# Two-layer modulated transformer step with retention, sink attention and convolutional FFN

A Trainium2 kernel in Tile, and a series of changes to it. Each change is traced through the code, then its result is given.

The kernel streams tiled weights from HBM, splits each 8-tile piece into float32r high and low parts on ScalarE and VectorE, and forms three matmul products per tile in PSUM. A Python event list interleaves these pieces with modulation matmuls (`modq`, `mod`), VectorE dot products and normalization steps. Attention and retention heads are generators in `side`; `step_side` advances them at the middle and the end of pieces, and their results go to `ytile` pairs that the `out` pieces read. The FFN's convolution and gating run as delayed `ffn_pair` steps through `run_later`. Semaphores and slots are derived from code order: each tag has a fixed number of slots, and a read is ordered after the writes that precede it in the code.

## The inputs

The reference program's inputs, by name, type and shape:

~~~text
x_prompt: float32 [1, 128, 2048]
x_sample: float32 [1, 128, 2048]
cache_k: float32 [1, 2, 2, 128, 128]
cache_v: float32 [1, 2, 2, 128, 128]
state_ret: float32 [1, 2, 2, 8, 128, 128]
c: float32 [1, 2048]
c_ctx: float32 [2048]
w_mod: float32 [2, 2048, 12288]
b_mod: float32 [2, 12288]
w_in: float32 [2, 2048, 5632]
w_out: float32 [2, 2048, 2048]
ret_log_decay: float32 [2, 2, 8]
ret_gn: float32 [2, 1024]
att_sink: float32 [2, 8]
w_up: float32 [2, 2048, 11264]
conv_w: float32 [2, 3, 11264]
conv_b: float32 [2, 11264]
w_down: float32 [2, 5632, 2048]
final_gain: float32 [2048]
~~~

## The kernel

This version passes the check below.

~~~python
from collections import deque
from contextlib import ExitStack
import concourse.bass as bass
import concourse.tile as tile
from concourse import mybir
from concourse._compat import with_exitstack
F32 = mybir.dt.float32
F32R = mybir.dt.float32r
BF16 = mybir.dt.bfloat16
AF = mybir.ActivationFunctionType
ALU = mybir.AluOpType
AX = mybir.AxisListType
P = 128
D = 2048
KC = D // P
DEPTH = 2
NH = 8
FF = 5632
FC = FF // P
EPS = 1e-6
SCALE = 128 ** -0.5
PIECE = 8
UNIT = 8
MUNIT = 16
LOOK = 3
RAWB = 5
MODB = 3
THIRDS = ((0, 16), (16, 16), (32, 12))
_C = {}
_n = 0
for _name, _w in (("ident", 128), ("bmod", DEPTH * 96), ("perm", 128), ("cos", 128), ("sin", 128), ("diff", 128),
                  ("idx", 4), ("convw", DEPTH * 3 * 2 * FC),
                  ("convb", DEPTH * 2 * FC), ("gn", DEPTH * NH), ("gain", KC), ("sink", DEPTH * NH),
                  ("lgd", DEPTH * 2 * NH)):
    _C[_name] = (_n, _w)
    _n += _w
NCST = _n
WIDE = 8
WNAME = {"kv": "w_in", "q": "w_in", "ret": "w_in", "out": "w_out", "up": "w_up", "down": "w_down"}
def build_work():
    groups, items = [], []
    def add(kind, l, ns, kcs, **kw):
        groups.append(dict(kind=kind, l=l, ns=ns, kcs=kcs, key=f"{WNAME[kind]}{l}", parts=1, **kw))
        return len(groups) - 1
    def item(gi, kcs, part=0, major=0):
        order = [(i, kc) for kc in kcs[:major] for i in range(4)]
        order += [(i, kc) for i in range(4) for kc in kcs[major:]]
        items.append(dict(g=gi, order=order, part=part))
    def duo(ga, gb):
        order = [(i, kc) for kc in full[:12] for i in range(8)]
        order += [(i + k, kc) for i in range(0, 8, 2) for k in range(2) for kc in full[12:]]
        items.append(dict(g=ga, gb=gb, order=order, part=0))
    full = list(range(KC))
    mix = list(range(8, 16)) + list(range(8))
    for l in range(DEPTH):
        heads = [add("kv", l, [40, 41, 42, 43], full)]
        heads += [add("q", l, [32 + 4 * g + i for i in range(4)], full, g=g) for g in range(2)]
        heads += [add("ret", l, [h, 8 + h, 16 + h, 24 + h], full, h=h) for h in range(NH)]
        if l == 0:
            for q in range(3):
                for gi in heads[:WIDE]:
                    groups[gi]["parts"] = 4
                    item(gi, full[4 * q:4 * q + 4], q)
            for i in (0, 1, 2, 8, 3, 4, 9, 5, 6, 7, 10):
                item(heads[i], full[12:] if i < WIDE else full, 3 if i < WIDE else 0)
        else:
            duo(heads[0], heads[1])
            for gi in heads[2:]:
                item(gi, full)
        for j in range(4):
            item(add("out", l, [4 * j + i for i in range(4)], mix), mix, major=12 if j == 0 else 0)
        for t, (c0, nc_) in enumerate(THIRDS):
            for c in range(c0, c0 + nc_, 2):
                gi = add("up", l, [c, FC + c, c + 1, FC + c + 1], full, c=c, c0=c0)
                if c == 2:
                    duo(gi - 1, gi)
                elif c > 2:
                    item(gi, full)
            kcs = list(range(nc_))
            for j in range(4):
                gi = add("down", l, [4 * j + i for i in range(4)], kcs, c0=c0, last=t == len(THIRDS) - 1)
                item(gi, kcs, major=nc_ - 4 if j == 0 else 0)
    pieces, units, length = [], [], {}
    for it in items:
        g = groups[it["g"]]
        key = g["key"]
        for a in range(0, len(it["order"]), PIECE):
            if not units or units[-1]["key"] != key or units[-1]["n"] == UNIT:
                if units:
                    pieces[-1]["lastp"] = True
                units.append(dict(key=key, n=0, off=length.get(key, 0), tiles=[]))
            u = units[-1]
            tiles = it["order"][a:a + PIECE]
            pieces.append(dict(u=len(units) - 1, a=u["n"], it=it, first=a == 0, tiles=tiles, lastp=False))
            base = g.get("c0", 0) if g["kind"] == "down" else 0
            ns = g["ns"] + (groups[it["gb"]]["ns"] if "gb" in it else [])
            u["tiles"] += [(base + kc, ns[n]) for n, kc in tiles]
            u["n"] += PIECE
            length[key] = length.get(key, 0) + PIECE
    pieces[-1]["lastp"] = True
    return groups, items, pieces, units, length
MU = KC * KC // MUNIT
PESEQ = [(0, 2), (0, 3)]
QSTART = [(0, 1 - i // 2, b) for b in range(4) for i in (0, 2)]
QMID = [(1, 2, 1), (1, 2, 2), (1, 2, 3)]
QNORM = {("up", 0): (0, 5, 0), ("kv", 1): (1, 2, 0), ("up", 1): (1, 5, 0)}
QSEQ = QSTART + QMID + list(QNORM.values())
DVESEQ = [(l, v, u) for l, v, n in ((0, 4, 0), (0, 5, 4), (1, 1, 0), (1, 0, 0), (1, 4, 0), (1, 3, 0), (1, 5, 4))
          for u in range(n, KC)]
DSHARE = {"kv": 0.38, "q": 0.38, "ret": 0.38, "out": 0.42, "up": 0.36, "down": 0.42}
@with_exitstack
def body(ctx: ExitStack, tc: tile.TileContext, io):
    nc = tc.nc
    groups, items, pieces, units, _ = build_work()
    events = []
    mods = [("mod", (l, v, u)) for l, v in PESEQ for u in range(MU)]
    mods += [("modq", (*q, h)) for q in QMID for h in range(MU // 4)]
    dots = [(*d, k) for d in DVESEQ for k in range(2)]
    issued = [0, 0]
    gstart = {}
    for j, p in enumerate(pieces):
        g = groups[p["it"]["g"]]
        gstart.setdefault((g["kind"], g["l"]), j)
    def mod_event():
        if issued[0] < len(mods):
            events.append(mods[issued[0]])
            issued[0] += 1
    def dot_event():
        if issued[1] < len(dots):
            l, v, u, k = dots[issued[1]]
            events.append(("dot", (l, v, u, k)))
            if (u, k) == (KC - 1, 1):
                events.append(("dend", (l, v)))
            issued[1] += 1
    ahead = 3 * 2 * WIDE
    knots = [(ahead, 0), (gstart["up", 0] - 6, 2 * MU), (gstart["kv", 1] + 16, 2 * MU),
             (gstart["out", 1] - 2, 11 * MU // 4)]
    def quota(j, knots):
        if j <= knots[0][0]:
            return 0
        for (a, x), (b, y) in zip(knots, knots[1:]):
            if j <= b:
                return x + (y - x) * (j - a) // (b - a)
        return knots[-1][1]
    first_use = {0: "kv", 1: "kv", 2: "out", 3: "up", 4: "up", 5: "down"}
    due = [gstart[first_use[v], l] - 6 for l, v, u, k in dots]
    room = [0.0] * len(pieces)
    for j, p in enumerate(pieces):
        g = groups[p["it"]["g"]]
        ends = any(gstart[k] - 6 < j <= gstart[k] + 12 for k in QNORM)
        if j >= ahead and not ends:
            room[j] = DSHARE[g["kind"]] if j >= gstart["out", 0] else 0.3
    plan, credit, nd = [0] * len(pieces), 0.0, 0
    for j in range(len(pieces)):
        while nd < len(dots) and due[nd] <= j:
            plan[j], nd = plan[j] + 1, nd + 1
        rate = max([sum(x <= d for x in due[nd:]) / max(sum(room[j:d]), 0.1) for d in sorted(set(due[nd:]))], default=0)
        credit = min(credit + room[j] * rate, 2.0)
        if room[j] and nd < len(dots) and (nd % 2 or credit >= 1):
            plan[j], credit, nd = 1, credit - 1, nd + 1
        if j + 1 < len(pieces) and room[j] and not room[j + 1] and nd % 2:
            plan[j], nd = plan[j] + 1, nd + 1
    def startup(b, i):
        for h in range(MU // 8):
            events.append(("modq", (0, 1 - i // 2, b, MU // 8 * (i % 2) + h)))
    for i in range(4):
        startup(0, i)
        if i == 1:
            events.append(("norm1", None))
        if i == 2:
            events.append(("norm2", None))
    events.append(("hu", (0, 0, range(0, 4))))
    events.append(("fin", None))
    events.append(("presplit", 1))
    events.append(("h", (0, 0, range(0, 4))))
    events.append(("presplit", LOOK))
    events.append(("tables", 0))
    nq = 2 * WIDE
    for j, p in enumerate(pieces):
        g = groups[p["it"]["g"]]
        kind, l = g["kind"], g["l"]
        if "gb" in p["it"] and p["first"]:
            w = 0 if kind == "kv" else 1
            start = j
            q = QNORM[kind, l]
            events.append(("modq", (*q, 1)))
            events.append(("norm1", None))
            for h in range(2, 4):
                events.append(("modq", (*q, h)))
            events.append(("norm2", None))
            for k in range(2):
                events.append(("h", (l, w, range(k, k + 1))))
            chunks = deque(range(2, KC))
        for (k, n), q in QNORM.items():
            if j == gstart[k, n] - 4:
                events.append(("modq", (*q, 0)))
        hs = []
        if "gb" in p["it"]:
            if (j - start) % 3 != 2:
                for _ in range(2):
                    if chunks:
                        hs.append(chunks.popleft())
            if hs:
                hs = (l, w, hs)
        events.append(("piece", (j, hs)))
        if j < 3 * nq:
            q, i = divmod(j, nq)
            if i in (0, 4, 7, 10):
                startup(q + 1, (0, 4, 7, 10).index(i))
            if i == 11:
                events.append(("fin", None))
            if i in (11, 13):
                events.append(("h2", (0, 0, 4 * q + i - 7)))
        elif issued[0] + 1 < quota(j, knots):
            mod_event()
            mod_event()
        for _ in range(plan[j]):
            dot_event()
    events.append(("norm1", None))
    events.append(("norm2", None))
    loads = {"main": [("main", i) for i in range(len(units))], "mod": []}
    def need(key):
        if key not in loads["mod"]:
            loads["mod"].append(key)
    for ev, arg in events:
        if ev in ("mod", "modq"):
            need((ev, arg))
        elif ev == "dot":
            need(("dot", arg[:3]))
    one = ctx.enter_context(tc.tile_pool(name="one", bufs=1))
    wp = ctx.enter_context(tc.tile_pool(name="wp", bufs=RAWB))
    vp = ctx.enter_context(tc.tile_pool(name="vp", bufs=MODB))
    sp_ = ctx.enter_context(tc.tile_pool(name="split", bufs=LOOK + 1))
    gp = ctx.enter_context(tc.tile_pool(name="grp", bufs=11))
    tp = ctx.enter_context(tc.tile_pool(name="tmp", bufs=1))
    ps_m = ctx.enter_context(tc.tile_pool(name="ps_m", bufs=5, space=bass.MemoryType.PSUM))
    ps_x = ctx.enter_context(tc.tile_pool(name="ps_x", bufs=2, space=bass.MemoryType.PSUM))
    ps_d = ctx.enter_context(tc.tile_pool(name="ps_d", bufs=1, space=bass.MemoryType.PSUM))
    cst = one.tile([P, NCST], F32, name="cst")
    xT = one.tile([P, KC, 256], F32, name="xT")
    hT = one.tile([P, KC, 512], F32R, name="hT")
    sc = one.tile([P, 2 * KC + 30], F32, name="sc")
    ones = one.tile([P, P], F32, name="ones")
    mean = one.tile([P, 1], F32, name="mean")
    mhalf = one.tile([P, 2], F32, name="mhalf")
    acc = one.tile([P, 2, D], F32, name="cbc")
    hua = one.tile([P, 4, 256], F32, name="hua")
    ssq = one.tile([P, 256], F32, name="ssq")
    rb = one.tile([P, 256], F32, name="rb")
    KT = one.tile([P, 2, 3, P], F32, name="KT")
    vtok = one.tile([P, 3, 2, P], F32, name="vtok")
    Dt = one.tile([P, NH, P], F32, name="Dt")
    dec = one.tile([P, 4, NH], F32, name="dec")
    def C(name, lo=0, n=None):
        o, w = _C[name]
        n = w - lo if n is None else n
        return cst[:, o + lo:o + lo + n]
    ident = C("ident")
    def aux():
        return ps_x.tile([P, 512], F32, tag="x", name="aux")
    modT = {}
    raw, nload, held = {}, {"main": 0, "mod": 0}, {"main": 0, "mod": 0}
    def pump():
        while nload["mod"] < len(loads["mod"]) and held["mod"] < MODB:
            key = loads["mod"][nload["mod"]]
            t = vp.tile([P, MUNIT * P], F32, tag="vec", name="vec")
            src = io["w_" + key[0]]
            if key[0] == "dot":
                at = (DVESEQ.index(key[1]),)
            else:
                at = ((PESEQ if key[0] == "mod" else QSEQ).index(key[1][:-1]), key[1][-1])
            for i in at:
                src = src[i]
            nc.sync.dma_start(t, src)
            raw[key] = t
            nload["mod"] += 1
            held["mod"] += 1
        while nload["main"] < len(units) and held["main"] < RAWB and nload["mod"] >= MU // 2:
            i = nload["main"]
            u = units[i]
            n = u["n"] * P
            t = wp.tile([P, UNIT * P], F32, tag="raw", name="raw")
            src = io[u["key"]][u["off"] * P * P:(u["off"] + u["n"]) * P * P]
            nc.sync.dma_start(t[:, :n], src.rearrange("(p f) -> p f", p=P))
            raw["main", i] = t
            nload["main"] += 1
            held["main"] += 1
    def done(key):
        held["main" if key[0] == "main" else "mod"] -= 1
        del raw[key]
        pump()
    md = [None]
    for l in range(DEPTH):
        modT[l] = one.tile([P, 6, KC, 2], F32, tag="modT", name="modT", bufs=2)
    def new_mod():
        md[0] = ps_d.tile([P, 512], F32, name="md")
    def close_mod(ps, l, v, b=None):
        mod_fin()
        ev = tp.tile([P, 512], F32, tag="t2", name="mev", bufs=4)
        nc.scalar.copy(ev, ps)
        def fin(ps):
            if b is None:
                dst = modT[l][:, v, :, :]
                bias = C("bmod", l * 96 + v * KC, KC).rearrange("p (j c) -> p c j", j=4)
                nc.vector.tensor_tensor(dst.rearrange("p (j c) s -> p c j s", j=4),
                                        ps.rearrange("p (c j s) -> p c j s", c=4, j=4)[:, :, :, 0:2],
                                        bias.unsqueeze(3).to_broadcast([P, 4, 4, 2]), op=ALU.add)
            else:
                dst = modT[l][:, v, 4 * b:4 * b + 4, :]
                nc.vector.tensor_reduce(dst, ps.rearrange("p (c j s) -> p c s j", c=4, j=4)[:, :, 0:2, :], axis=AX.X,
                                        op=ALU.add)
                bias = C("bmod", l * 96 + v * KC + 4 * b, 4)
                nc.vector.tensor_tensor(dst, dst, bias.unsqueeze(2).to_broadcast([P, 4, 2]), op=ALU.add)
            if v in (1, 4):
                nc.vector.tensor_scalar_add(dst, dst, 1.0)
        pend.append((fin, ev))
    def emit_modq(l, v, b, h):
        key = ("modq", (l, v, b, h))
        t = raw[key]
        if h == 0:
            new_mod()
        nk = 4 * KC // MU
        for i in range(nk):
            kc = nk * h + i
            j = kc % 4
            nc.tensor.matmul(md[0][32 * j:32 * j + 32, :], sc[:, 2 * kc:2 * kc + 32], t[:, 512 * i:512 * i + 512],
                             start=kc < 4, stop=kc >= 12)
        done(key)
        if h == MU // 4 - 1:
            close_mod(md[0], l, v, b)
    def emit_mod(l, v, u):
        key = ("mod", (l, v, u))
        t = raw[key]
        if u == 0:
            new_mod()
        for j in range(4):
            nc.tensor.matmul(md[0][32 * j:32 * j + 32, :], sc[:, 2 * u:2 * u + 32], t[:, 512 * j:512 * j + 512],
                             start=u == 0, stop=u == MU - 1)
        done(key)
        if u == MU - 1:
            close_mod(md[0], l, v)
    def emit_dot(l, v, u, k):
        key = ("dot", (l, v, u))
        nc.vector.scalar_tensor_tensor(hua.rearrange("p c t -> p (c t)").bitcast(BF16), raw[key], 1.0, acc[:, k, :],
                                       op0=ALU.mult, op1=ALU.mult, accum_out=modT[l][:, v, u, k:k + 1])
        if k == 1:
            done(key)
    def end_dots(l, v):
        u = min(d[2] for d in DVESEQ if d[:2] == (l, v))
        dst = modT[l][:, v, u:, :]
        bias = C("bmod", l * 96 + v * KC + u, KC - u)
        nc.vector.tensor_tensor(dst, dst, bias.unsqueeze(2).to_broadcast([P, KC - u, 2]), op=ALU.add)
        if v in (1, 4):
            nc.vector.tensor_scalar_add(dst, dst, 1.0)
    def cond_task():
        nc.scalar.dma_start(acc, io["cb"])
        for _ in range(4):
            yield
        for k in range(2):
            for i in range(2):
                c = acc[:, k, 1024 * i:1024 * i + 1024]
                nc.scalar.activation(c, c, AF.Silu)
            yield
    pend = []
    def mod_fin():
        if not pend:
            return
        fin, ev = pend.pop()
        ps = aux()
        for i in range(4):
            nc.tensor.transpose(ps[:, P * i:P * i + P], ev[:, P * i:P * i + P], ident)
        fin(ps)
    side = deque()
    def step_side():
        mod_fin()
        while side:
            t = side[0]
            if len(side) > 1 and t[1] and side[1][1] and t[2] > side[1][2] + 3:
                t = side[1]
            try:
                next(t[0])
                t[2] += 1
                return
            except StopIteration:
                side.remove(t)
    def add_side(task, twin=False):
        side.append([task, twin, 0])
    hi_t, lo_t = {}, {}
    nsplit = [0]
    def split_upto(n):
        while nsplit[0] < min(n, len(pieces)):
            j = nsplit[0]
            p = pieces[j]
            key = ("main", p["u"])
            r = raw[key][:, p["a"] * P:(p["a"] + PIECE) * P]
            hi = sp_.tile([P, PIECE * P], F32R, tag="hi", name="hi")
            lo = sp_.tile([P, PIECE * P], F32R, tag="lo", name="lo")
            nc.scalar.copy(hi, r)
            nc.vector.tensor_tensor(lo, r, hi.bitcast(F32), op=ALU.subtract)
            hi_t[j], lo_t[j] = hi, lo
            if p["lastp"]:
                done(key)
            nsplit[0] += 1
    def square(kc):
        x = xT[:, kc, :]
        if kc == 0:
            nc.scalar.activation(ssq, x, AF.Square)
        else:
            t = tp.tile([P, 256], F32, tag="t1", name="sq", bufs=3)
            nc.scalar.activation(t, x, AF.Square)
            if kc == KC - 1:
                diag[0] = t
            else:
                nc.vector.tensor_tensor(ssq, ssq, t, op=ALU.add)
    def chunks(t):
        return t.rearrange("p s (k t) -> p (s k) t", t=256)
    def square_out(kc):
        square(kc)
        nc.scalar.activation(chunks(acc)[:, kc, :], xT[:, kc, :], AF.Copy, scale=C("gain", kc, 1))
    def once(f, *args):
        f(*args)
        yield
    diag = [None]
    def norm1():
        ps = aux()
        for s in range(2):
            for t in (ssq, diag[0]):
                nc.tensor.matmul(ps[:, s:s + 1], t[:, P * s:P * s + P], mean, start=t is ssq, stop=t is not ssq)
        ms = tp.tile([P, 2], F32, tag="ms", name="ms")
        nc.vector.tensor_scalar_add(ms, ps[:, 0:2], EPS)
        rs = tp.tile([P, 2], F32, tag="rs", name="rs")
        nc.gpsimd.tensor_tensor(rs, ms, mhalf, op=ALU.pow)
        dg = tp.tile([P, 256], F32, tag="t1", name="dg", bufs=3)
        nc.vector.tensor_scalar_mul(dg[:, 0:P], ident, rs[:, 0:1])
        nc.scalar.activation(dg[:, P:256], ident, AF.Copy, scale=rs[:, 1:2])
        diag[0] = dg
    def norm2():
        ps = aux()
        nc.tensor.matmul(ps[:, 0:256], ones, diag[0], start=True, stop=True)
        nc.scalar.copy(rb, ps[:, 0:256])
        return ps
    hu = {}
    def emit_hu(l, w, kcs, ahead=True):
        m = modT[l]
        for kc in kcs:
            if ahead:
                u = hua[:, kc % 4, :]
            else:
                u = tp.tile([P, 256], F32, tag="t1", name="hu", bufs=3)
            hu[kc] = u
            for s in range(2):
                a = slice(P * s, P * s + P)
                nc.vector.scalar_tensor_tensor(u[:, a], xT[:, kc, a], m[:, 3 * w + 1, kc, s:s + 1], rb[:, a],
                                               op0=ALU.mult, op1=ALU.mult)
    def emit_h2(l, w, kc, between=lambda: None):
        m = modT[l]
        t = tp.tile([P, 2, 256], F32, tag="t2", name="ht", bufs=4)
        nc.vector.tensor_tensor(t, xT[:, kc:kc + 2, :], rb.unsqueeze(1).to_broadcast([P, 2, 256]), op=ALU.mult)
        between()
        for i in range(2):
            for s in range(2):
                a = slice(P * s, P * s + P)
                nc.scalar.activation(t[:, i, a], t[:, i, a], AF.Identity, bias=m[:, 3 * w, kc + i, s:s + 1],
                                     scale=m[:, 3 * w + 1, kc + i, s:s + 1])
        hi = hT[:, kc:kc + 2, 0:256]
        nc.scalar.copy(hi, t)
        nc.vector.tensor_tensor(hT[:, kc:kc + 2, 256:512], t, hi.bitcast(F32), op=ALU.subtract)
    def emit_h(l, w, kcs, between=None):
        m = modT[l]
        emit_hu(l, w, [kc for kc in kcs if kc not in hu], ahead=False)
        us = [hu.pop(kc) for kc in kcs]
        if between:
            between()
        for kc, u in zip(kcs, us):
            for s in range(2):
                a = slice(P * s, P * s + P)
                sh = m[:, 3 * w, kc, s:s + 1]
                nc.scalar.activation(hT[:, kc, a], u[:, a], AF.Identity, bias=sh)
        for kc, u in zip(kcs, us):
            for s in range(2):
                a = slice(P * s, P * s + P)
                sh = m[:, 3 * w, kc, s:s + 1]
                nc.vector.scalar_tensor_tensor(hT[:, kc, 256 + P * s:384 + P * s], u[:, a], sh,
                                               hT[:, kc, a].bitcast(F32), op0=ALU.add, op1=ALU.subtract)
    cur = {}
    def emit_piece(j):
        p = pieces[j]
        it = p["it"]
        gi = it["g"]
        g = groups[gi]
        if g["parts"] > 1:
            wide_piece(j, p, gi, g)
            return
        if "gb" in it:
            duo_piece(j, p, it)
            return
        if p["first"]:
            cur.clear()
            cur["ps"] = [None] * 4
            cur["n"] = [0] * 4
        nk = len(it["order"]) // 4
        fin = []
        for i, (n, kc) in enumerate(p["tiles"]):
            c = cur["n"]
            single = g["ns"][n] >= KC - 2 and last_add(g)
            b = n if single else n // 2 * 2
            if cur["ps"][b] is None:
                cur["ps"][b] = ps_m.tile([P, 512], F32, tag="m", name="acc")
            out = cur["ps"][b][:, 256 * (n - b):256 * (n - b) + 256]
            c[n] += 1
            src = Y(kc) if g["kind"] in ("out", "down") else hT[:, kc, :]
            triple(out, j, i, src, c[n] == 1 and n == b, c[n] == nk)
            if c[n] == nk and (single or n % 2 == 1):
                fin.append((n, cur["ps"][b], single))
            if i == PIECE // 2 - 1 and len(side) > 1:
                step_side()
        del hi_t[j], lo_t[j]
        for n, ps, single in fin:
            if single:
                evac_one(g, g["ns"][n], ps)
            else:
                evac(gi, g, n, ps)
        run_later()
    def wide_piece(j, p, gi, g):
        n0, part = p["tiles"][0][0], p["it"]["part"]
        ps = ps_m.tile([P, 512], F32, tag="m", name="acc")
        for i, (n, kc) in enumerate(p["tiles"]):
            out = ps[:, 256 * (n - n0):256 * (n - n0) + 256]
            k = kc % 4
            triple(out, j, i, hT[:, kc, :], k == 0, k == 3)
            if i == PIECE // 2 - 1 and len(side) > 1:
                step_side()
        del hi_t[j], lo_t[j]
        if part == 0:
            if n0 == 0:
                grp[gi] = gp.tile([P, 4, 256], F32, tag="g4", name="grp")
            nc.scalar.copy(grp[gi][:, n0:n0 + 2, :], ps.rearrange("p (n t) -> p n t", n=2))
        else:
            r = grp[gi][:, n0:n0 + 2, :]
            nc.vector.tensor_tensor(r, ps.rearrange("p (n t) -> p n t", n=2), r, op=ALU.add)
        if part == g["parts"] - 1 and n0 == 2:
            start_task(gi, g)
    def triple(out, j, i, src, first, last):
        hi, lo = (t[j][:, P * i:P * i + P] for t in (hi_t, lo_t))
        nc.tensor.matmul(out, hi, src[:, 0:256], start=first, stop=False, skip_group_check=True)
        nc.tensor.matmul(out, hi, src[:, 256:512], start=False, stop=False, skip_group_check=True)
        nc.tensor.matmul(out, lo, src[:, 0:256], start=False, stop=last, skip_group_check=True)
    def duo_piece(j, p, it):
        if p["first"]:
            cur.clear()
            cur["ps"] = [ps_m.tile([P, 512], F32, tag="m", name="acc") for _ in range(4)]
        for i, (n, kc) in enumerate(p["tiles"]):
            out = cur["ps"][n // 2][:, 256 * (n % 2):256 * (n % 2) + 256]
            triple(out, j, i, hT[:, kc, :], kc == 0 and n % 2 == 0, kc == KC - 1)
        del hi_t[j], lo_t[j]
        n, kc = p["tiles"][-1]
        if kc == KC - 1:
            gi = it["gb"] if n >= 4 else it["g"]
            evac(gi, groups[gi], n % 4, cur["ps"][n // 2])
        run_later()
    def start_task(gi, g):
        kind, l, r = g["kind"], g["l"], grp.pop(gi)
        if kind == "kv":
            add_side(kv_task(l, r))
        elif kind == "q":
            add_side(q_task(l, g["g"], r))
        elif kind == "ret":
            add_side(ret_task(l, g["h"], r), True)
    ytile = {}
    def Y(kc, new=False):
        if new and kc // 2 not in ytile:
            ytile[kc // 2] = gp.tile([P, 2, 512], F32R, tag="g4", name="ypair")
        return ytile[kc // 2][:, kc % 2, :]
    grp = {}
    later, fresh = [], []
    def run_later():
        for t in list(later):
            if next(t, None) is None:
                later.remove(t)
        later.extend(fresh)
        fresh.clear()
    def last_add(g):
        return g["kind"] == "out" or g["kind"] == "down" and g["last"]
    def evac_one(g, nt, ps):
        l, v = g["l"], 2 if g["kind"] == "out" else 5
        for s in range(2):
            a = slice(P * s, P * s + P)
            nc.vector.scalar_tensor_tensor(xT[:, nt, a], ps[:, a], modT[l][:, v, nt, s:s + 1], xT[:, nt, a],
                                           op0=ALU.mult, op1=ALU.add)
        fresh.append(once(square_out if g["kind"] == "down" and l == DEPTH - 1 else square, nt))
        if nt == KC - 1:
            ytile.clear()
    def evac(gi, g, n, ps):
        kind, l = g["kind"], g["l"]
        pv = ps.rearrange("p (n t) -> p n t", n=2)
        if kind == "up":
            c = g["c"] + n // 2
            fresh.append(ffn_pair(l, pv, c, c - g["c0"]))
        elif kind in ("kv", "q", "ret"):
            if n == 1:
                grp[gi] = gp.tile([P, 4, 256], F32, tag="g4", name="grp")
            nc.scalar.copy(grp[gi][:, n - 1:n + 1, :], pv)
            if n == 3:
                start_task(gi, g)
        else:
            nt = g["ns"][n - 1]
            v = 2 if kind == "out" else 5
            t = tp.tile([P, 512], F32, tag="t2", name="gx", bufs=4)
            tv = t.rearrange("p (n t) -> p n t", n=2)
            for i in range(2):
                for s in range(2):
                    nc.scalar.activation(tv[:, i, P * s:P * s + P], pv[:, i, P * s:P * s + P], AF.Copy,
                                         scale=modT[l][:, v, nt + i, s:s + 1])
            nc.vector.tensor_tensor(xT[:, nt:nt + 2, :], tv, xT[:, nt:nt + 2, :], op=ALU.add)
            for i in range(2):
                if last_add(g):
                    fresh.append(once(square_out if kind == "down" and l == DEPTH - 1 else square, nt + i))
            if nt + 1 == KC - 1:
                ytile.clear()
            if nt == 0 and kind == "down" and g["last"] and l + 1 < DEPTH:
                add_side(layer_tables(l + 1))
    def ffn_pair(l, pv, c, ca):
        o = []
        cv = tp.tile([P, 2, 2, P], F32, tag="t2", name="cv", bufs=4)
        for k in range(2):
            f = c + k * FC
            src = pv[:, k, :].rearrange("p (s t) -> p s t", s=2)
            t = cv[:, k, :, :]
            w = C("convw", (l * 3 + 1) * 2 * FC + f, 1)
            nc.scalar.activation(t, src, AF.Identity, bias=C("convb", l * 2 * FC + f, 1), scale=w)
        yield True
        for k in range(2):
            f = c + k * FC
            src = pv[:, k, :].rearrange("p (s t) -> p s t", s=2)
            t = cv[:, k, :, :]
            w = [C("convw", (l * 3 + j) * 2 * FC + f, 1) for j in range(3)]
            nc.vector.scalar_tensor_tensor(t[:, :, 1:P], src[:, :, 0:P - 1], w[0], t[:, :, 1:P],
                                           op0=ALU.mult, op1=ALU.add)
            nc.vector.scalar_tensor_tensor(t[:, :, 0:P - 1], src[:, :, 1:P], w[2], t[:, :, 0:P - 1],
                                           op0=ALU.mult, op1=ALU.add)
            o.append(t.rearrange("p s t -> p (s t)"))
        yield True
        nc.scalar.activation(o[0], o[0], AF.Silu)
        nc.vector.tensor_tensor(o[1], o[0], o[1], op=ALU.mult)
        yield True
        split_act(ca, o[1])
    def split_act(kc, src):
        y = Y(kc, True)
        nc.scalar.copy(y[:, 0:256], src)
        nc.vector.tensor_tensor(y[:, 256:512], src, y[:, 0:256].bitcast(F32), op=ALU.subtract)
    def layer_tables(l):
        for d in range(2):
            lg = C("lgd", (2 * l + d) * NH, NH)
            nc.vector.tensor_scalar_mul(dec[:, d, :], lg, C("idx", d, 1))
            nc.vector.tensor_scalar_mul(dec[:, 2 + d, :], lg, C("idx", 2 + d, 1))
        nc.scalar.activation(dec, dec, AF.Exp)
        nc.vector.tensor_scalar_mul(dec[:, 2:4, :], dec[:, 2:4, :], SCALE)
        yield
        for h in range(NH):
            t = tp.tile([P, 256], F32, tag="t1", name="dtmp", bufs=3)[:, 0:P]
            nc.vector.tensor_scalar(Dt[:, h, :], C("diff"), 0.0, C("lgd", 2 * l * NH + h, 1), op0=ALU.max,
                                    op1=ALU.mult)
            nc.vector.tensor_scalar(t, C("diff"), 0.0, C("lgd", (2 * l + 1) * NH + h, 1), op0=ALU.min,
                                    op1=ALU.mult)
            nc.vector.tensor_tensor(Dt[:, h, :], Dt[:, h, :], t, op=ALU.subtract)
            yield
        nc.scalar.activation(Dt, Dt, AF.Exp)
        nc.vector.tensor_tensor(Dt, Dt, ident.unsqueeze(1).to_broadcast([P, NH, P]), op=ALU.add)
        yield
    def rope(dst, src, n):
        ps = aux()
        v = ps[:, 0:n * P].rearrange("p (n t) -> p n t", n=n)
        nc.tensor.matmul(v, C("perm"), src, start=True, stop=True)
        t = tp.tile([P, 4, P], F32, tag="t2", name="rt", bufs=4)[:, 0:n, :]
        nc.vector.tensor_tensor(t, v, C("sin").unsqueeze(1).to_broadcast([P, n, P]), op=ALU.mult)
        nc.vector.tensor_tensor(dst, src, C("cos").unsqueeze(1).to_broadcast([P, n, P]), op=ALU.mult)
        nc.vector.tensor_tensor(dst, dst, t, op=ALU.add)
    def kv_task(l, r):
        nc.scalar.dma_start(KT[:, :, 2, :], io["cache_kT"][l])
        nc.scalar.dma_start(vtok[:, 2, :, :], io["cache_v"][l])
        yield
        nc.scalar.dma_start(io["new_kT"][l], r[:, 0:2, 0:P])
        nc.scalar.dma_start(io["new_vT"][l], r[:, 2:4, 0:P])
        rope(KT[:, :, 1, :], r[:, 0:2, P:256], 2)
        nc.scalar.copy(KT[:, :, 0, :], r[:, 0:2, 0:P])
        ps = aux()
        for s in range(2):
            for k in range(2):
                nc.tensor.transpose(ps[:, (2 * s + k) * P:(2 * s + k + 1) * P], r[:, 2 + k, P * s:P * s + P], ident)
        nc.scalar.copy(vtok[:, 0:2, :, :], ps.rearrange("p (s k d) -> p s k d", s=2, k=2))
        yield
    def q_task(l, g, r):
        yield
        rope(r[:, :, P:256], r[:, :, P:256], 4)
        yield
        batches = ((0, range(4)), (1, range(2)), (1, range(2, 4)))
        prs = {}
        def scores(j):
            s, heads = batches[j]
            nh = len(heads)
            nb = 4 // nh
            ps = aux()
            for i, h in enumerate(heads):
                rhs = KT[:, g, 0, :] if s == 0 else KT[:, g, 1:3, :]
                nc.tensor.matmul(ps[:, i * nb * P:(i + 1) * nb * P], r[:, h, P * s:P * s + P], rhs,
                                 start=True, stop=True)
            sv = ps.rearrange("p (h k) -> p h k", h=nh)
            st = tp.tile([P, 5, 4], F32, tag="st", name="st", bufs=2)
            mx, es, sm, rc, nm = (st[:, i, 0:nh] for i in range(5))
            sink = C("sink", l * NH + 4 * g + heads[0], nh)
            nc.vector.tensor_reduce(mx, sv, axis=AX.X, op=ALU.max)
            nc.vector.scalar_tensor_tensor(mx, mx, SCALE, sink, op0=ALU.mult, op1=ALU.max)
            nc.vector.tensor_tensor(es, sink, mx, op=ALU.subtract)
            nc.vector.tensor_scalar_mul(nm, mx, -1.0)
            pr = tp.tile([P, 512], F32, tag="t2", name="pr", bufs=4)
            pv = pr.rearrange("p (h k) -> p h k", h=nh)
            nc.scalar.activation(es, es, AF.Exp)
            for i in range(nh):
                nc.scalar.activation(pv[:, i, :], sv[:, i, :], AF.Exp, bias=nm[:, i:i + 1], scale=SCALE,
                                     accum_out=sm[:, i:i + 1])
            prs[j] = pr, pv, sm, es, rc, nh, nb
        def norm(j):
            pr, pv, sm, es, rc, nh, nb = prs[j]
            nc.vector.tensor_tensor(sm, sm, es, op=ALU.add)
            nc.vector.reciprocal(rc, sm)
            nc.vector.tensor_tensor(pv, pv, rc.unsqueeze(2).to_broadcast([P, nh, nb * P]), op=ALU.mult)
            prs[j] = pr
        def flip(j):
            pr = prs.pop(j)
            ps = aux()
            for i in range(4):
                nc.tensor.transpose(ps[:, P * i:P * i + P], pr[:, P * i:P * i + P], ident)
            pt = tp.tile([P, 512], F32, tag="t2", name="pt", bufs=4)
            nc.scalar.copy(pt, ps)
            prs[j, "t"] = pt
        def mix(j):
            s, heads = batches[j]
            nh = len(heads)
            nb = 4 // nh
            ps = aux()
            o = ps[:, 0:nh * P].rearrange("p (h t) -> p h t", h=nh)
            ptv = prs.pop((j, "t")).rearrange("p (h b t) -> p h b t", h=nh, b=nb)
            for b in range(nb):
                nc.tensor.matmul(o, vtok[:, s + b, g, :], ptv[:, :, b, :], start=b == 0, stop=b == nb - 1)
            for i in range(0, nh, 2):
                c = 8 + 4 * g + heads[i]
                Y(c, True)
                yt = ytile[c // 2]
                hi = yt[:, :, P * s:P * s + P]
                nc.scalar.copy(hi, o[:, i:i + 2, :])
                nc.vector.tensor_tensor(yt[:, :, 256 + P * s:384 + P * s], o[:, i:i + 2, :], hi.bitcast(F32),
                                        op=ALU.subtract)
        for step in ([(scores, 0)], [(scores, 1)], [(norm, 0)], [(norm, 1), (flip, 0)], [(scores, 2), (mix, 0)],
                     [(flip, 1), (norm, 2)], [(mix, 1)], [(flip, 2)], [(mix, 2)]):
            for f, j in step:
                f(j)
            yield
    s0 = {}
    horder = []
    for it in items:
        g = groups[it["g"]]
        if g["kind"] == "ret" and it["part"] == g["parts"] - 1:
            horder.append((g["l"], g["h"]))
    def load_s0(i):
        if i >= len(horder):
            return
        l, h = horder[i]
        s0[l, h] = gp.tile([P, 2, P], F32, tag="s0", name="s0", bufs=2)
        nc.scalar.dma_start(s0[l, h], io["state"][l, h])
    def ret_task(l, h, r):
        yield
        q, k, v = (r[:, i, :] for i in range(3))
        ps = aux()
        for s in range(2):
            a = slice(P * s, P * s + P)
            nc.tensor.matmul(ps[:, a], k[:, a], q[:, a], start=True, stop=True)
            nc.tensor.transpose(ps[:, 256 + P * s:384 + P * s], v[:, a], ident)
        ra = tp.tile([P, 4, P], F32, tag="t2", name="ra", bufs=4)
        st, vt = ra[:, 0:2, :], ra[:, 2:4, :]
        nc.vector.scalar_tensor_tensor(st, ps[:, 0:256].rearrange("p (s t) -> p s t", s=2), SCALE,
                                       Dt[:, h, :].unsqueeze(1).to_broadcast([P, 2, P]), op0=ALU.mult, op1=ALU.mult)
        nc.scalar.copy(vt, ps[:, 256:512].rearrange("p (s t) -> p s t", s=2))
        ps2 = aux()
        nc.tensor.transpose(ps2[:, 0:P], k[:, 0:P], ident)
        rk = tp.tile([P, 4, P], F32, tag="t2", name="rk", bufs=4)
        kt, vd = rk[:, 0, :], rk[:, 1:3, :]
        nc.scalar.copy(kt, ps2[:, 0:P])
        nc.scalar.activation(r[:, 3, :], r[:, 3, :], AF.Silu)
        yield
        for d in range(2):
            nc.vector.tensor_scalar_mul(vd[:, d, :], vt[:, 0, :], dec[:, 2 + d, h:h + 1])
        ps = aux()
        for s in range(2):
            nc.tensor.matmul(ps[:, P * s:P * s + P], st[:, s, :], vt[:, s, :], start=True, stop=True)
        nc.tensor.matmul(ps[:, 256:512], q[:, P:256], s0[l, h], start=True, stop=True)
        ro = tp.tile([P, 4, P], F32, tag="t2", name="ro", bufs=4)
        o, kv = ro[:, 0:2, :], ro[:, 2:4, :]
        load_s0(horder.index((l, h)) + 2)
        nc.scalar.copy(o, ps[:, 0:256].rearrange("p (s t) -> p s t", s=2))
        for d in range(2):
            nc.vector.scalar_tensor_tensor(o[:, 1, :], ps[:, 256 + P * d:384 + P * d], dec[:, d, h:h + 1], o[:, 1, :],
                                           op0=ALU.mult, op1=ALU.add)
        yield
        ps = aux()
        nc.tensor.matmul(ps[:, 0:256], kt, vd, start=True, stop=True)
        nc.scalar.copy(kv, ps[:, 0:256].rearrange("p (s t) -> p s t", s=2))
        nc.scalar.dma_start(io["new_state"][l, h], kv)
        bs = tp.tile([P, 2, 6], F32, tag="bs", name="bs")
        ag = tp.tile([P, 2, 2], F32, tag="ag", name="ag")
        rs = tp.tile([P, 2], F32, tag="grs", name="grs")
        for s in range(2):
            nc.vector.bn_stats(bs[:, s, :], o[:, s, :])
        for s in range(2):
            nc.vector.bn_aggr(ag[:, s, :], bs[:, s, :])
        nc.vector.tensor_scalar_add(rs, ag[:, :, 1], EPS)
        nc.gpsimd.tensor_tensor(rs, rs, mhalf, op=ALU.pow)
        yield
        for s in range(2):
            nc.vector.tensor_scalar(o[:, s, :], o[:, s, :], ag[:, s, 0:1], rs[:, s:s + 1], op0=ALU.subtract,
                                    op1=ALU.mult)
        yield
        ps = aux()
        for s in range(2):
            nc.tensor.transpose(ps[:, P * s:P * s + P], o[:, s, :], ident)
        yf = tp.tile([P, 256], F32, tag="t1", name="ry", bufs=3)
        nc.vector.scalar_tensor_tensor(yf, ps[:, 0:256], C("gn", l * NH + h, 1), r[:, 3, :], op0=ALU.mult,
                                       op1=ALU.mult)
        split_act(h, yf)
        yield
    with tc.manual_schedule():
        nc.gpsimd.memset(sc, 0.0)
        nc.sync.dma_start(sc[:, 0:2 * KC], io["cc"])
        pump()
        early = _C["perm"][0]
        nc.scalar.dma_start(cst[:, :early], io["cst"][:, :early])
        for i in range(2):
            nc.scalar.dma_start(xT[:, 8 * i:8 * i + 8, :], io["xT"][:, 8 * i:8 * i + 8, :])
        nc.gpsimd.memset(ones, 1.0)
        nc.gpsimd.memset(mean, 1.0 / D)
        nc.gpsimd.memset(mhalf, -0.5)
        nc.scalar.activation(sc[:, 0:2 * KC], sc[:, 0:2 * KC], AF.Silu)
        for kc in range(KC):
            square(kc)
        for ev, arg in events:
            if ev == "mod":
                emit_mod(*arg)
            elif ev == "dot":
                emit_dot(*arg)
            elif ev == "dend":
                end_dots(*arg)
            elif ev == "modq":
                emit_modq(*arg)
            elif ev == "presplit":
                split_upto(arg)
            elif ev == "fin":
                mod_fin()
            elif ev == "norm1":
                while later or fresh:
                    run_later()
                norm1()
                mod_fin()
            elif ev == "norm2":
                norm2()
            elif ev == "tables":
                nc.scalar.dma_start(cst[:, early:], io["cst"][:, early:])
                load_s0(0)
                load_s0(1)
                add_side(layer_tables(arg))
                add_side(cond_task())
            elif ev == "hu":
                emit_hu(*arg)
            elif ev == "h2":
                emit_h2(*arg)
            elif ev == "h":
                emit_h(*arg)
            else:
                j, hs = arg
                if hs:
                    emit_h2(hs[0], hs[1], hs[2][0], lambda: split_upto(j + LOOK + 1))
                else:
                    split_upto(j + LOOK + 1)
                emit_piece(j)
                step_side()
        for i, (a, b) in enumerate(((0, 1), (1, 4), (4, 8), (8, 12), (12, 16))):
            nc.vector.tensor_tensor(xT[:, a:b, :], chunks(acc)[:, a:b, :],
                                    rb.unsqueeze(1).to_broadcast([P, b - a, 256]), op=ALU.mult)
            (nc.sync, nc.scalar)[i % 2].dma_start(io["yT"][:, a:b, :], xT[:, a:b, :])
def layout(inputs):
    import numpy as np
    a = {k: np.asarray(v) for k, v in inputs.items()}
    f = np.float32
    arrays = {}
    groups, _, _, units, length = build_work()
    for key, n in length.items():
        arrays[key] = np.empty(n * P * P, f)
    tiled = {}
    for u in units:
        key = u["key"]
        if key not in tiled:
            w = a[key[:-1]][int(key[-1])]
            tiled[key] = w.reshape(w.shape[0] // P, P, w.shape[1] // P, P)
        t = tiled[key][[k for k, _ in u["tiles"]], :, [n for _, n in u["tiles"]], :]
        arrays[key][u["off"] * P * P:(u["off"] + u["n"]) * P * P] = t.transpose(1, 0, 2).reshape(-1)
    wm = a["w_mod"].reshape(DEPTH, MU // 4, 4 * KC // MU, P, 6, 4, 512)
    arrays["w_modq"] = np.stack([wm[l, :, :, :, v, b].transpose(0, 2, 1, 3).reshape(MU // 4, P, MUNIT * P) for l, v, b in QSEQ])
    wm = a["w_mod"].reshape(DEPTH, MU, KC // MU, P, 6, D)
    arrays["w_mod"] = np.stack([wm[l, :, :, :, v].transpose(0, 2, 1, 3).reshape(MU, P, MUNIT * P) for l, v in PESEQ])
    wm = a["w_mod"].reshape(DEPTH, D, 6, KC, P)
    arrays["w_dot"] = np.stack([wm[l, :, v, u].T for l, v, u in DVESEQ])
    arrays["cb"] = np.ascontiguousarray(np.broadcast_to(np.stack([a["c_ctx"].reshape(D), a["c"].reshape(D)]), (P, 2, D)))
    xp = a["x_prompt"].reshape(P, KC, P).transpose(2, 1, 0)
    xs = a["x_sample"].reshape(P, KC, P).transpose(2, 1, 0)
    arrays["xT"] = np.ascontiguousarray(np.concatenate([xp, xs], axis=2))
    arrays["cache_kT"] = np.ascontiguousarray(a["cache_k"][0].transpose(0, 3, 1, 2))
    arrays["cache_v"] = np.ascontiguousarray(a["cache_v"][0].transpose(0, 2, 1, 3))
    arrays["state"] = np.ascontiguousarray(a["state_ret"][0].transpose(0, 2, 3, 1, 4))
    cst = np.zeros((P, NCST), f)
    def put(name, v):
        o, w = _C[name]
        cst[:, o:o + w] = np.asarray(v, f).reshape(P, w)
    i = np.arange(P)
    put("ident", np.eye(P))
    j = i % 64
    perm = np.zeros((P, P))
    low = j < 32
    perm[i[low] + 32, i[low]] = -1.0
    perm[i[~low] - 32, i[~low]] = 1.0
    put("perm", perm)
    inv = f(10000.0) ** (-np.arange(32, dtype=f) / f(32))
    ang_r = (i // 64).astype(f)[:, None] * inv
    ang_c = (i % 64).astype(f)[:, None] * inv
    ang = np.concatenate([ang_r, ang_r, ang_c, ang_c], axis=1)
    put("cos", np.cos(ang).T)
    put("sin", np.sin(ang).T)
    put("diff", i[None, :] - i[:, None])
    put("idx", np.stack([i + 1, P - i, P - 1 - i, i], axis=1))
    put("bmod", a["b_mod"].reshape(DEPTH * 96, P).T)
    put("convw", a["conv_w"].reshape(-1, P).T)
    put("convb", a["conv_b"].reshape(-1, P).T)
    put("gn", a["ret_gn"].reshape(-1, P).T)
    put("gain", a["final_gain"].reshape(-1, P).T)
    put("sink", np.broadcast_to(a["att_sink"].reshape(-1), (P, DEPTH * NH)))
    put("lgd", np.broadcast_to(a["ret_log_decay"].reshape(-1), (P, DEPTH * 2 * NH)))
    arrays["cst"] = cst
    cc = np.stack([a["c_ctx"].reshape(KC, P).T, a["c"].reshape(KC, P).T], axis=2)
    arrays["cc"] = np.ascontiguousarray(cc.reshape(P, 2 * KC))
    return arrays
OUTS = {
    "yT": (P, KC, 256),
    "new_kT": (DEPTH, P, 2, P),
    "new_vT": (DEPTH, P, 2, P),
    "new_state": (DEPTH, NH, P, 2, P),
}
def kernel(**inputs):
    import numpy as np
    import concourse.bacc as bacc
    from concourse.bass_utils import run_bass_kernel_spmd
    nc = bacc.Bacc("TRN2", target_bir_lowering=False, num_devices=1, dynamic_dma_scratch_size=1024)
    arrays = {f"in_{k}": v for k, v in layout(inputs).items()}
    io = {}
    for k, v in arrays.items():
        io[k[3:]] = nc.dram_tensor(k, v.shape, mybir.dt.from_np(v.dtype), kind="ExternalInput").ap()
    for k, s in OUTS.items():
        io[k] = nc.dram_tensor(f"out_{k}", s, F32, kind="ExternalOutput").ap()
    with tile.TileContext(nc) as tc:
        body(tc, io)
    r = run_bass_kernel_spmd(nc, [arrays], core_ids=[0])
    res = {k: np.asarray(r.results[0][f"out_{k}"]) for k in OUTS}
    y = res["yT"].transpose(2, 1, 0).reshape(256, D)
    nk = res["new_kT"].transpose(0, 2, 3, 1)[None]
    nv = res["new_vT"].transpose(0, 2, 3, 1)[None]
    ns = res["new_state"].transpose(0, 3, 1, 2, 4)[None]
    out = (y[None, :P], y[None, P:], nk, nv, ns)
    return tuple(np.ascontiguousarray(o) for o in out)
~~~

## The check

Each version is built for the chip and then run in the instruction-level simulator with its race detector on. The run must end, and the outputs must be finite and agree with the reference within bounds. A version can fail by a data race (a PSUM bank conflict among them), a semaphore race, a deadlock, NaN or inf, wrong values, a read of memory that it has not written, or a refusal by the build. The simulator fills memory that was never written with NaN and refuses most reads of bytes that still belong to an earlier tile. Tile gives a tile its slot at its first write; tiles of one tag take their slots in the order in which the code first writes them, while other ready work may be reordered; a deadlock over slots is found when the kernel is built.

## Change 1, to the kernel above

~~~diff
--- before.py
+++ after.py
@@ -795,12 +795,11 @@
         nc.tensor.matmul(ps[:, 256:512], q[:, P:256], s0[l, h], start=True, stop=True)
         ro = tp.tile([P, 4, P], F32, tag="t2", name="ro", bufs=4)
         o, kv = ro[:, 0:2, :], ro[:, 2:4, :]
-        load_s0(horder.index((l, h)) + 2)
         nc.scalar.copy(o, ps[:, 0:256].rearrange("p (s t) -> p s t", s=2))
+        yield
         for d in range(2):
             nc.vector.scalar_tensor_tensor(o[:, 1, :], ps[:, 256 + P * d:384 + P * d], dec[:, d, h:h + 1], o[:, 1, :],
                                            op0=ALU.mult, op1=ALU.add)
-        yield
         ps = aux()
         nc.tensor.matmul(ps[:, 0:256], kt, vd, start=True, stop=True)
         nc.scalar.copy(kv, ps[:, 0:256].rearrange("p (s t) -> p s t", s=2))
@@ -822,7 +821,7 @@
         ps = aux()
         for s in range(2):
             nc.tensor.transpose(ps[:, P * s:P * s + P], o[:, s, :], ident)
-        yf = tp.tile([P, 256], F32, tag="t1", name="ry", bufs=3)
+        yf = tp.tile([P, 256], F32, tag="t1", name="ry", bufs=4)
         nc.vector.scalar_tensor_tensor(yf, ps[:, 0:256], C("gn", l * NH + h, 1), r[:, 3, :], op0=ALU.mult,
                                        op1=ALU.mult)
         split_act(h, yf)
~~~

The change drops the `load_s0` call inside `ret_task`, moves one `yield` ahead of the two decay updates of `o`, and asks for `ry` with `bufs=4`. Two things are to be checked: whether the `aux` tile `ps` can stay live across the moved `yield` with two slots in `ps_x`, and whether `s0[l, h]` exists and is loaded for every head that reads it.

In `ret_task`, the `aux` tile with the `o` and state products is now held from the third `yield` into the fourth step. Every other `aux` user reads its tile within the same stage; the second stage's `ps` is read by `st` and `vt` before `ps2` is written, so one slot serves them. A trailing twin reaches step 3 only when the leader's count exceeds 5, past its own hold. One of two slots stays free.

`load_s0(0)` and `load_s0(1)` fill `s0` for `horder`'s first two heads, 5 and 0. Nothing else calls `load_s0`, so head 1's `s0[l, h]` is a missing key: a second fault. `step_side` advances only `side[0]` and `side[1]`, so head 1 starts after head 5 is exhausted.

Head 5's sixth step comes earlier and asks for `tag="t1", name="ry", bufs=4`. Tag `t1` was given three slots by `sq` in `square(1)`, then used so by `dg` and `dtmp`. One tag has one slot count, so the build refuses this line first.

Verdict: the build refuses it.

Result: the version was refused by the build.

~~~text
AssertionError: In a pool, same tags must have the same bufs, align_bytes and offset, but bufs 4 != 3 or align_bytes 32 != 32 or offset None != None for t1
  line 965, in kernel: body(tc, io)
  line 882, in body: step_side()
  line 381, in step_side: next(t[0])
  line 824, in ret_task: yf = tp.tile([P, 256], F32, tag="t1", name="ry", bufs=4)
~~~

## Change 2, to the kernel above

~~~diff
--- before.py
+++ after.py
@@ -102,10 +102,10 @@
 MU = KC * KC // MUNIT
 PESEQ = [(0, 2), (0, 3)]
 QSTART = [(0, 1 - i // 2, b) for b in range(4) for i in (0, 2)]
-QMID = [(1, 2, 1), (1, 2, 2), (1, 2, 3)]
+QMID = []
 QNORM = {("up", 0): (0, 5, 0), ("kv", 1): (1, 2, 0), ("up", 1): (1, 5, 0)}
 QSEQ = QSTART + QMID + list(QNORM.values())
-DVESEQ = [(l, v, u) for l, v, n in ((0, 4, 0), (0, 5, 4), (1, 1, 0), (1, 0, 0), (1, 4, 0), (1, 3, 0), (1, 5, 4))
+DVESEQ = [(l, v, u) for l, v, n in ((0, 4, 0), (0, 5, 4), (1, 1, 0), (1, 0, 0), (1, 2, 4), (1, 4, 0), (1, 3, 0), (1, 5, 4))
           for u in range(n, KC)]
 DSHARE = {"kv": 0.38, "q": 0.38, "ret": 0.38, "out": 0.42, "up": 0.36, "down": 0.42}
 @with_exitstack
@@ -133,8 +133,7 @@
                 events.append(("dend", (l, v)))
             issued[1] += 1
     ahead = 3 * 2 * WIDE
-    knots = [(ahead, 0), (gstart["up", 0] - 6, 2 * MU), (gstart["kv", 1] + 16, 2 * MU),
-             (gstart["out", 1] - 2, 11 * MU // 4)]
+    knots = [(ahead - 5, 0), (gstart["out", 0], 3 * MU // 2), (gstart["up", 0] - 6, 2 * MU)]
     def quota(j, knots):
         if j <= knots[0][0]:
             return 0
@@ -148,8 +147,11 @@
     for j, p in enumerate(pieces):
         g = groups[p["it"]["g"]]
         ends = any(gstart[k] - 6 < j <= gstart[k] + 12 for k in QNORM)
-        if j >= ahead and not ends:
-            room[j] = DSHARE[g["kind"]] if j >= gstart["out", 0] else 0.3
+        if not ends:
+            if j >= gstart["out", 0]:
+                room[j] = DSHARE[g["kind"]]
+            elif j >= ahead or j >= 2 * WIDE and j % (2 * WIDE) >= 11:
+                room[j] = 0.3
     plan, credit, nd = [0] * len(pieces), 0.0, 0
     for j in range(len(pieces)):
         while nd < len(dots) and due[nd] <= j:
@@ -211,7 +213,7 @@
                 events.append(("fin", None))
             if i in (11, 13):
                 events.append(("h2", (0, 0, 4 * q + i - 7)))
-        elif issued[0] + 1 < quota(j, knots):
+        if j >= ahead - 5 and not hs and issued[0] + 1 < quota(j, knots):
             mod_event()
             mod_event()
         for _ in range(plan[j]):
@@ -411,7 +413,7 @@
             if kc == KC - 1:
                 diag[0] = t
             else:
-                nc.vector.tensor_tensor(ssq, ssq, t, op=ALU.add)
+                (nc.gpsimd if kc < 10 else nc.vector).tensor_tensor(ssq, ssq, t, op=ALU.add)
     def chunks(t):
         return t.rearrange("p s (k t) -> p (s k) t", t=256)
     def square_out(kc):
@@ -611,7 +613,7 @@
                 for s in range(2):
                     nc.scalar.activation(tv[:, i, P * s:P * s + P], pv[:, i, P * s:P * s + P], AF.Copy,
                                          scale=modT[l][:, v, nt + i, s:s + 1])
-            nc.vector.tensor_tensor(xT[:, nt:nt + 2, :], tv, xT[:, nt:nt + 2, :], op=ALU.add)
+            nc.gpsimd.tensor_tensor(xT[:, nt:nt + 2, :], tv, xT[:, nt:nt + 2, :], op=ALU.add)
             for i in range(2):
                 if last_add(g):
                     fresh.append(once(square_out if kind == "down" and l == DEPTH - 1 else square, nt + i))
@@ -750,8 +752,8 @@
                 nc.scalar.copy(hi, o[:, i:i + 2, :])
                 nc.vector.tensor_tensor(yt[:, :, 256 + P * s:384 + P * s], o[:, i:i + 2, :], hi.bitcast(F32),
                                         op=ALU.subtract)
-        for step in ([(scores, 0)], [(scores, 1)], [(norm, 0)], [(norm, 1), (flip, 0)], [(scores, 2), (mix, 0)],
-                     [(flip, 1), (norm, 2)], [(mix, 1)], [(flip, 2)], [(mix, 2)]):
+        for step in ([(scores, 0)], [(scores, 1)], [(norm, 0)], [(norm, 1)], [(flip, 0)], [(scores, 2), (mix, 0)],
+                     [(flip, 1)], [(norm, 2), (mix, 1)], [], [(flip, 2)], [(mix, 2)]):
             for f, j in step:
                 f(j)
             yield
~~~

The change computes most of layer 1's attention gate with dots instead of `modq` matmuls, starts dots and `mod` events earlier, moves some additions to `nc.gpsimd`, and lengthens `q_task`. Two things are to be checked: whether `acc` is loaded and through its Silu before the first `emit_dot` reads it, and whether every `ytile` pair is written before an `out` piece reads it.

`cond_task` loads `acc` on its first step and applies Silu on its fifth and sixth. It waits behind the ten yields of `layer_tables`; with two entries in `side`, two steps run per piece, so its load falls in piece 5 and its second Silu at the end of piece 9. `room[j]` is zero before piece 27, and the earliest `due` is 114. Every `emit_dot` follows both Silus in the code, so its reads are ordered behind them.

`q_task` now takes 13 steps and `ret_task` 6. In layer 0 the second `q_task` ends in piece 66, and `out` reads kc 8 to 15 in pieces 88 to 91. The eight heads need 48 steps: one in piece 66, 40 in pieces 67 to 86, one in 87, two each in 88 and 89, one each in 90 and 91. Head 7's `split_act` is the last. The first `out` item has `major` 12, so kc 4 to 7 are first read in piece 94.

In layer 1 head 7 steps alone, once per piece, and ends in the fifth `out` piece; the seventh reads it.

Verdict: it passes the check.

Result: the version passed the check.

## Change 3, on top of change 2

~~~diff
--- before.py
+++ after.py
@@ -107,7 +107,7 @@
 QSEQ = QSTART + QMID + list(QNORM.values())
 DVESEQ = [(l, v, u) for l, v, n in ((0, 4, 0), (0, 5, 4), (1, 1, 0), (1, 0, 0), (1, 2, 4), (1, 4, 0), (1, 3, 0), (1, 5, 4))
           for u in range(n, KC)]
-DSHARE = {"kv": 0.38, "q": 0.38, "ret": 0.38, "out": 0.42, "up": 0.36, "down": 0.42}
+DSHARE = {"kv": 0.5, "q": 0.5, "ret": 0.5, "out": 0.5, "up": 0.32, "down": 0.42}
 @with_exitstack
 def body(ctx: ExitStack, tc: tile.TileContext, io):
     nc = tc.nc
@@ -121,6 +121,7 @@
     for j, p in enumerate(pieces):
         g = groups[p["it"]["g"]]
         gstart.setdefault((g["kind"], g["l"]), j)
+        g.setdefault("first", j)
     def mod_event():
         if issued[0] < len(mods):
             events.append(mods[issued[0]])
@@ -413,7 +414,7 @@
             if kc == KC - 1:
                 diag[0] = t
             else:
-                (nc.gpsimd if kc < 10 else nc.vector).tensor_tensor(ssq, ssq, t, op=ALU.add)
+                nc.vector.tensor_tensor(ssq, ssq, t, op=ALU.add)
     def chunks(t):
         return t.rearrange("p s (k t) -> p (s k) t", t=256)
     def square_out(kc):
@@ -502,9 +503,22 @@
             cur["n"] = [0] * 4
         nk = len(it["order"]) // 4
         fin = []
+        c = cur["n"]
         for i, (n, kc) in enumerate(p["tiles"]):
-            c = cur["n"]
             single = g["ns"][n] >= KC - 2 and last_add(g)
+            if halves(j, g):
+                src = Y(kc) if g["kind"] == "down" else hT[:, kc, :]
+                if cur["ps"][n] is None:
+                    cur["ps"][n] = ps_m.tile([P, 512], F32, tag="m", name="acc")
+                out = cur["ps"][n]
+                c[n] += 1
+                nc.tensor.matmul(out, hi_t[j][:, P * i:P * i + P], src, start=c[n] == 1, stop=False,
+                                 skip_group_check=True)
+                nc.tensor.matmul(out[:, 0:256], lo_t[j][:, P * i:P * i + P], src[:, 0:256], start=False,
+                                 stop=c[n] == nk, skip_group_check=True)
+                if c[n] == nk:
+                    fin.append((n, out, single))
+                continue
             b = n if single else n // 2 * 2
             if cur["ps"][b] is None:
                 cur["ps"][b] = ps_m.tile([P, 512], F32, tag="m", name="acc")
@@ -518,7 +532,18 @@
                 step_side()
         del hi_t[j], lo_t[j]
         for n, ps, single in fin:
-            if single:
+            if halves(j, g):
+                if n % 2 == 0:
+                    cur["r"] = tp.tile([P, 512], F32, tag="t2", name="r", bufs=4)
+                r = cur["r"][:, 256 * (n % 2):256 * (n % 2) + 256]
+                t = tp.tile([P, 256], F32, tag="t1", name="tb", bufs=3)
+                nc.scalar.copy(t, ps[:, 256:512])
+                nc.vector.tensor_tensor(r, ps[:, 0:256], t, op=ALU.add)
+                if single:
+                    evac_one(g, g["ns"][n], r)
+                elif n % 2 == 1:
+                    evac(gi, g, n, cur["r"])
+            elif single:
                 evac_one(g, g["ns"][n], ps)
             else:
                 evac(gi, g, n, ps)
@@ -581,6 +606,8 @@
                 later.remove(t)
         later.extend(fresh)
         fresh.clear()
+    def halves(j, g):
+        return g["l"] == DEPTH - 1 and g["kind"] in ("up", "down") and g["first"] >= gstart["down", DEPTH - 1]
     def last_add(g):
         return g["kind"] == "out" or g["kind"] == "down" and g["last"]
     def evac_one(g, nt, ps):
@@ -613,7 +640,7 @@
                 for s in range(2):
                     nc.scalar.activation(tv[:, i, P * s:P * s + P], pv[:, i, P * s:P * s + P], AF.Copy,
                                          scale=modT[l][:, v, nt + i, s:s + 1])
-            nc.gpsimd.tensor_tensor(xT[:, nt:nt + 2, :], tv, xT[:, nt:nt + 2, :], op=ALU.add)
+            nc.vector.tensor_tensor(xT[:, nt:nt + 2, :], tv, xT[:, nt:nt + 2, :], op=ALU.add)
             for i in range(2):
                 if last_add(g):
                     fresh.append(once(square_out if kind == "down" and l == DEPTH - 1 else square, nt + i))
@@ -753,7 +780,7 @@
                 nc.vector.tensor_tensor(yt[:, :, 256 + P * s:384 + P * s], o[:, i:i + 2, :], hi.bitcast(F32),
                                         op=ALU.subtract)
         for step in ([(scores, 0)], [(scores, 1)], [(norm, 0)], [(norm, 1)], [(flip, 0)], [(scores, 2), (mix, 0)],
-                     [(flip, 1)], [(norm, 2), (mix, 1)], [], [(flip, 2)], [(mix, 2)]):
+                     [(flip, 1), (norm, 2)], [(mix, 1)], [(flip, 2)], [(mix, 2)]):
             for f, j in step:
                 f(j)
             yield
~~~

The change gives late layer-1 `up` and `down` groups one 512-wide accumulator per output, adds its halves into `r`, retunes `DSHARE`, returns additions to `nc.vector`, and shortens `q_task`. Two things are to be checked: whether `ps_m`'s five slots suffice when each output holds its own bank, and whether `r` keeps its `t2` slot until the delayed steps of `ffn_pair` have read it.

`halves` covers layer 1's `down` groups and the `up` groups after the first of them. An `up` item finishes one output before opening the next, and `fin` copies and adds its bank into SBUF in the same piece. The widest case is the first `down` item: its first piece walks kc 0 across four outputs and opens four banks. The last unhalved `up` pair still holds one, because `ffn_pair` reads it in the `run_later` calls of the next two pieces. Four plus one is five, the size of `ps_m`. The pair before it was read out by the sixth piece of the same `up` item.

In a halved `up` item, outputs finish in the second, fourth, sixth and eighth pieces. The first `r` is complete in the fourth; `ffn_pair` writes `cv` in the fifth and reads `r` for the last time in the sixth, where the second `r` is first written. `split_act` ends that `cv` in the eighth. At most three `t2` tiles are live, against four slots. A `down` pair needs `r` and `gx`, two slots, and the final `cv` ends in the fourth piece of the first `down` item, before the first such `r`.

Verdict: it passes the check.

Result: the version passed the check.

## Change 4, on top of change 3

~~~diff
--- before.py
+++ after.py
@@ -102,12 +102,12 @@
 MU = KC * KC // MUNIT
 PESEQ = [(0, 2), (0, 3)]
 QSTART = [(0, 1 - i // 2, b) for b in range(4) for i in (0, 2)]
-QMID = []
+QMID = [(1, 2, 1), (1, 2, 2), (1, 2, 3)]
 QNORM = {("up", 0): (0, 5, 0), ("kv", 1): (1, 2, 0), ("up", 1): (1, 5, 0)}
 QSEQ = QSTART + QMID + list(QNORM.values())
-DVESEQ = [(l, v, u) for l, v, n in ((0, 4, 0), (0, 5, 4), (1, 1, 0), (1, 0, 0), (1, 2, 4), (1, 4, 0), (1, 3, 0), (1, 5, 4))
+DVESEQ = [(l, v, u) for l, v, n in ((0, 4, 0), (0, 5, 4), (1, 1, 0), (1, 0, 0), (1, 4, 0), (1, 3, 0), (1, 5, 4))
           for u in range(n, KC)]
-DSHARE = {"kv": 0.5, "q": 0.5, "ret": 0.5, "out": 0.5, "up": 0.32, "down": 0.42}
+DSHARE = {"kv": 0.38, "q": 0.38, "ret": 0.38, "out": 0.42, "up": 0.36, "down": 0.42}
 @with_exitstack
 def body(ctx: ExitStack, tc: tile.TileContext, io):
     nc = tc.nc
@@ -134,7 +134,8 @@
                 events.append(("dend", (l, v)))
             issued[1] += 1
     ahead = 3 * 2 * WIDE
-    knots = [(ahead - 5, 0), (gstart["out", 0], 3 * MU // 2), (gstart["up", 0] - 6, 2 * MU)]
+    knots = [(ahead - 5, 0), (gstart["out", 0], 3 * MU // 2), (gstart["up", 0] - 6, 2 * MU), (gstart["kv", 1] + 16, 2 * MU),
+             (gstart["out", 1] - 2, 11 * MU // 4)]
     def quota(j, knots):
         if j <= knots[0][0]:
             return 0
@@ -374,8 +375,14 @@
             nc.tensor.transpose(ps[:, P * i:P * i + P], ev[:, P * i:P * i + P], ident)
         fin(ps)
     side = deque()
-    def step_side():
+    def step_side(middle=False):
         mod_fin()
+        twins = len(side) > 1 and side[0][1] and side[1][1]
+        if not (middle and twins):
+            one_stage()
+            if twins:
+                one_stage()
+    def one_stage():
         while side:
             t = side[0]
             if len(side) > 1 and t[1] and side[1][1] and t[2] > side[1][2] + 3:
@@ -529,7 +536,7 @@
             if c[n] == nk and (single or n % 2 == 1):
                 fin.append((n, cur["ps"][b], single))
             if i == PIECE // 2 - 1 and len(side) > 1:
-                step_side()
+                step_side(True)
         del hi_t[j], lo_t[j]
         for n, ps, single in fin:
             if halves(j, g):
@@ -556,7 +563,7 @@
             k = kc % 4
             triple(out, j, i, hT[:, kc, :], k == 0, k == 3)
             if i == PIECE // 2 - 1 and len(side) > 1:
-                step_side()
+                step_side(True)
         del hi_t[j], lo_t[j]
         if part == 0:
             if n0 == 0:
~~~

The change restores the `QMID` matmuls and earlier `DSHARE`, and makes `step_side` run both stages for twin tasks at the end of a piece instead of one in its middle. Two things are to be checked: whether every `ytile` pair is written before the `out` piece that reads it, and whether two consecutive `one_stage` calls leave enough `aux` and `t2` slots for both twins.

`q_task` takes 12 steps here and `ret_task` 6. In layer 0 the second `q_task` finishes kc 12 to 15 at the end of piece 65; `out` reads them from piece 90. The heads need 48 steps: three in piece 66, two at each end of pieces 67 to 85, one in 86, two each in 87 and 88, one each in 89 and 90. The last is head 7's `split_act`, and the `out` item first reads kc 7 in piece 94. In layer 1 head 7 is alone, takes its sixth step in the fifth `out` piece, and is read in the seventh.

Each `aux` tile of `ret_task` is written and read inside one stage, and only the second stage uses two, so consecutive stages need no more than two slots.

For `t2`, a head holds `ra` and `rk` after step 2, `rk` and `ro` after step 3, `ro` after steps 4 and 5. The `+ 3` rule lets a trailing head reach step 2 only with the leader at 5 or more, step 3 only at 6. That is three tiles, and a pending `mev` makes four of four.

Verdict: it passes the check.

Result: the version passed the check.

## Change 5, on top of change 2

~~~diff
--- before.py
+++ after.py
@@ -821,6 +821,7 @@
             nc.vector.tensor_scalar(o[:, s, :], o[:, s, :], ag[:, s, 0:1], rs[:, s:s + 1], op0=ALU.subtract,
                                     op1=ALU.mult)
         yield
+        yield
         ps = aux()
         for s in range(2):
             nc.tensor.transpose(ps[:, P * s:P * s + P], o[:, s, :], ident)
~~~

The change adds a second `yield` in `ret_task` between the normalization of `o` and its transposes, so each head takes one more side step. Two things are to be checked: whether `ro`, held one stage longer, leaves enough `t2` slots for the twin task and other users, and whether `split_act` has written each head's half of `ytile` before an `out` piece reads it through `Y`.

`ro` is first written in step 3 and its `o` part is now last read in step 7. The `+ 3` rule lets a trailing head take step 3 only with the leader at 6 or more, holding one `ro`. The trailing head has `ra`, `rk` and its own `ro`, so four tiles meet four `t2` slots, and `ra` is read out within that stage.

`ret_task` now takes seven steps, with `split_act` in the seventh, so eight heads need 56. In layer 0 the second `q_task` ends at the middle of piece 66. Head steps then number one in piece 66 and two in each of pieces 67 to 93: 55 in all. Piece 94 is the seventh `out` piece. At its middle `side` holds only head 7, so `len(side) > 1` is false and no step runs.

Its fourth tile reads `Y(7)`. Head 6's `split_act` allocated pair 3, so the lookup succeeds, but head 7's half is written only by the `step_side` after the piece. The matmul reads bytes that an earlier `grp` tile left in that `g4` slot; on a chip they would enter the sum.

Verdict: it reads memory that it has not written, or goes out of bounds.

Result: the version read memory that it had not written, or went out of bounds.

~~~text
RuntimeError: Attempt to read data for sbuf tensor ypair_3778 (id: 460) accessed memory that's potentially conflicting with
  - grp_682 (line 538, id: 116)
~~~
